# A change to a kernel

A Trainium2 kernel in Tile. Each change is traced through the code before it is run; then its result is given, and at the end why.

## The inputs

From the reference program:

~~~python
D_MODEL = 2048
BATCH = 1
SEQ = 256
DEPTH = 1
DEC_BATCH = 8
DEC_SEQ = 4
PAST_LEN = 256
PAGE_SIZE = 128
HEAD_DIM = 128
SB_HEADS = D_MODEL // (2 * HEAD_DIM)
SB_WIDTH = SB_HEADS * HEAD_DIM
SB_LOGIT_OFFSET = -6.0
MEM_HEADS = 4
MEM_WIDTH = MEM_HEADS * HEAD_DIM
MEM_LEN = 256
CONV_WIDTH = D_MODEL // 4
CONV_TAPS = 31
CONV_HIST = CONV_TAPS - 1
N_BRANCH = 3
D_FF = 4 * D_MODEL
Q_BLOCK = 128
EPS = 1e-6
IN_COLS = 2 * CONV_WIDTH + 3 * SB_WIDTH + MEM_WIDTH + N_BRANCH * D_MODEL
SPLIT_POINTS = (CONV_WIDTH, 2 * CONV_WIDTH, 2 * CONV_WIDTH + SB_WIDTH, 2 * CONV_WIDTH + 2 * SB_WIDTH,
                2 * CONV_WIDTH + 3 * SB_WIDTH, 2 * CONV_WIDTH + 3 * SB_WIDTH + MEM_WIDTH)
kernel_name = 'gated_conformer_stickbreak_memory_decoder_step'
~~~

The reference program's inputs, by name, type and shape:

~~~text
x_prompt: float32 [1, 256, 2048]
x_sample: float32 [8, 4, 2048]
mem_prompt: float32 [1, 256, 2048]
cache_sb_k: float32 [1, 20, 128, 8, 128]
cache_sb_v: float32 [1, 20, 128, 8, 128]
page_table: int32 [8, 2]
state_conv: float32 [1, 8, 30, 512]
cache_mem_k: float32 [1, 8, 256, 4, 128]
cache_mem_v: float32 [1, 8, 256, 4, 128]
g_mix: float32 [1, 2048]
w_in: float32 [1, 2048, 10752]
b_gate: float32 [1, 6144]
w_dw: float32 [1, 31, 512]
b_dw: float32 [1, 512]
g_conv_ln: float32 [1, 512]
b_conv_ln: float32 [1, 512]
w_conv_out: float32 [1, 512, 2048]
g_q_sb: float32 [1, 128]
g_k_sb: float32 [1, 128]
b_sb: float32 [1, 8]
w_sb_out: float32 [1, 1024, 2048]
g_mem: float32 [1, 2048]
w_mem_kv: float32 [1, 2048, 1024]
g_q_mem: float32 [1, 128]
g_k_mem: float32 [1, 128]
w_mem_out: float32 [1, 512, 2048]
w_o: float32 [1, 2048, 2048]
g_mlp: float32 [1, 2048]
w_up: float32 [1, 2048, 8192]
w_down: float32 [1, 8192, 2048]
~~~

## The kernel

This version passes the check below. Parts that the changes do not touch are left out, as marked.

~~~python
from contextlib import ExitStack
import concourse.bass as bass
import concourse.tile as tile
from concourse import mybir
from concourse._compat import with_exitstack
F32 = mybir.dt.float32
F32R = mybir.dt.float32r
I32 = mybir.dt.int32
U16 = mybir.dt.uint16
AF = mybir.ActivationFunctionType
ALU = mybir.AluOpType
AX = mybir.AxisListType
P = 128
D_MODEL = 2048
KT = D_MODEL // P
NP = 256
NB = 8
NQ = 4
NS = NB * NQ
T = NP + NS
SH = 8
MH = 4
HD = 128
ML = 256
MT = ML // P
MW = MH * HD
CW = 512
CT = CW // P
TAPS = 31
HIST = TAPS - 1
D_FF = 8192
EPS = 1e-6
SCALE = HD ** -0.5
SLAB = 8 * P
N_SLABS = 504
C_GMIX, C_GMEM, C_GMLP, C_BGATE = 0, 16, 32, 48
C_WDW = 96
C_BDW = C_WDW + CT * TAPS
C_GLN = C_BDW + CT
C_BLN = C_GLN + CT
C_GQ = C_BLN + CT
C_GK, C_GQM, C_GKM = C_GQ + 1, C_GQ + 2, C_GQ + 3
C_BSB = C_GQ + 4
C_BROW = C_BSB + SH
NCV = C_BROW + 2
K_ID, K_CAUS, K_SNEW = 0, 128, 256
NKM = 288
class Flag:
    def __init__(self):
        self.at = None
class Ask:
    def __init__(self, engine, us, flags=(), late=0.0, **take):
        self.engine, self.us, self.flags, self.late, self.take = engine, us, flags, late, take
class Job:
    def __init__(self, gen, rank, at):
        self.gen, self.rank, self.ready, self.ask, self.engine = gen, rank, at, None, None
class Order:
    HOP = 0.15
    SLACK = {"PE": 0.8, "SP": 0.8, "ACT": 0.1, "DVE": 0.1, "POOL": 0.1}
    def __init__(self, pools):
        self.free = {e: 0.0 for e in ("PE", "DVE", "ACT", "POOL", "SP")}
        self.pools = {p: [0.0] * n for p, n in pools.items()}
        self.jobs = []
        self.now = None
        self.dma = 0.0
        self.idle = {}
    def add(self, gen, rank, at=None):
        job = Job(gen, rank, self.now.ready if at is None and self.now else at or 0.0)
        self.jobs.append(job)
        was, self.now = self.now, job
        self.step(job)
        self.now = was
    def step(self, job):
        try:
            job.ask = next(job.gen)
        except StopIteration:
            self.jobs.remove(job)
    def set(self, flag):
        flag.at = self.now.ready
    def give(self, pool, n=1):
        self.pools[pool] += [self.now.ready] * n
    def landed(self, kb):
        self.dma = max(self.dma, self.now.ready + 1.2) + kb / 340.0
        return self.dma + 0.8
    def run(self):
        while self.jobs:
            best = {}
            for job in self.jobs:
                a = job.ask
                lag = self.HOP + self.SLACK[a.engine]
                t = job.ready + (lag if job.engine not in (None, a.engine) else 0.0)
                if any(f.at is None for f in a.flags):
                    continue
                for f in a.flags:
                    t = max(t, f.at + lag)
                t += a.late
                short = False
                for p, n in a.take.items():
                    times = sorted(self.pools[p])
                    if len(times) < n:
                        short = True
                        break
                    t = max(t, times[n - 1])
                if short:
                    continue
                t = max(t, self.free[a.engine])
                best.setdefault(a.engine, []).append((t, job))
            assert best, [(j.gen.__name__, j.ask.engine, j.ask.take, [f.at for f in j.ask.flags]) for j in self.jobs]
            engine, t0 = min(((e, min(t for t, _ in c)) for e, c in best.items()), key=lambda x: x[1])
            t, job = min((c for c in best[engine] if c[0] <= t0 + 0.02),
                         key=lambda c: (c[1].rank() if callable(c[1].rank) else c[1].rank, c[0]))
            a = job.ask
            for p, n in a.take.items():
                self.pools[p] = sorted(self.pools[p])[n:]
            if engine == "PE":
                k = int(self.free["PE"] // 50)
                self.idle[k] = self.idle.get(k, 0.0) + t - self.free["PE"]
            self.free[engine] = t + a.us
            job.ready, job.engine, self.now = t + a.us, engine, job
            self.step(job)
            self.now = None
def dve(n, *flags, **take):
    return Ask("DVE", 0.155 + n / 950.0, flags, **take)
def act(n, *flags, **take):
    return Ask("ACT", 0.22 + n / 1170.0, flags, **take)
def pool(n, *flags, **take):
    return Ask("POOL", 0.3 + n / 420.0, flags, **take)
def pe(us, *flags, **take):
    return Ask("PE", us, flags, **take)
def sp(*flags, **take):
    return Ask("SP", 0.45, flags, **take)
APART = 320
AHEAD, HOME = 4, 36
PAD = 64
GRP = 32
SHIFT = 5
MM = 0.13
MM_MEM = 0.2267
@with_exitstack
def tile_decoder_step(ctx: ExitStack, tc: tile.TileContext, xT, mem0, memT, wall, cvec, kmat, ptab,
# ... lines 141 to 143 left out
    PS = bass.MemoryType.PSUM
    bufs = {"wr": 4, "w": 4, "a": 75, "t": 11, "k4": 10, "s": 8, "pm": 4, "pa": 3, "pl": 1}
    def open_pool(name, n, space=None):
        if space is None:
            return ctx.enter_context(tc.tile_pool(name=name, bufs=n))
        return ctx.enter_context(tc.tile_pool(name=name, bufs=n, space=space))
# ... lines 150 to 157 left out
    give, add, done = order.give, order.add, order.set
    cnt = [0]
    def tl(p, shape, dt=F32):
        cnt[0] += 1
        return pools[p].tile(shape, dt, tag=p, name=f"{p}_{cnt[0]}")
    def bank(p):
        return tl(p, [P, 512])
    LN_EXP, SIGM = "natural_log_exp_and_others", "sigmoid_and_others"
    table = [LN_EXP]
    def act_fn(tables, out, src, func, **kw):
        if table[0] != tables:
            nc.scalar.preload_act_table_set(tables)
            table[0] = tables
            order.free["ACT"] += 1.3
            if order.now is not None:
                order.now.ready += 1.3
        nc.scalar.activation(out, src, func, **kw)
    nc.scalar.preload_act_table_set(LN_EXP)
    eps = cpool.tile([P, 1], F32, name="eps")
    nc.gpsimd.memset(eps, EPS)
    ones_s = cpool.tile([P, P + T], F32, name="ones_s")
# ... lines 179 to 181 left out
    cv = cpool.tile([P, NCV], F32, name="cv")
    cm = tl("k4", [P, 1024])
    first = cm[:, C_BGATE:C_BGATE + 2 * ML].rearrange("p (k t) -> p k t", k=2)
# ... lines 185 to 189 left out
    km = cpool.tile([P, NKM], F32, name="km")
    pt = cpool.tile([1, 2 * NB], I32, name="pt")
# ... lines 192 to 194 left out
    rx = cpool.tile([P, T], F32, name="rx")
    r2 = rx
    rm = cpool.tile([P, MT], F32, name="rm")
    nm = [cpool.tile([P, MT * MH], F32, name=f"nm{i}") for i in range(4)]
    sm_mx, sm_sum, sm_rc = (cpool.tile([P, 2], F32, name=f"sm{i}") for i in range(3))
    kn = cpool.tile([P, SH, NS], F32, name="kn")
    vs = cpool.tile([P, 4 * NS], F32, name="vs")
    vn = cpool.tile([P, 2, HD], F32, name="vn")
    qs = cpool.tile([P, SH, NS], F32, name="qs")
    def col(c):
        return cv[:, c:c + 1]
    def blocks2(x, n):
        return bass.AP(tensor=x.tensor, offset=x.offset, ap=[list(x.ap[0]), [256, 2], [1, n]])
    def twice(x, n):
        return bass.AP(tensor=x.tensor, offset=x.offset, ap=[list(x.ap[0]), [0, 2], [1, n]])
    class Slab:
        def __init__(self, parts):
            self.parts = parts
            self.landed = [Flag() for _ in range(parts)]
            self.split = [Flag() for _ in range(parts)]
    slabs = [Slab(2 if s < 2 * KT // 2 else 1) for s in range(N_SLABS)]
    at_slab = [0, 0.0]
    def packed(s, c):
        n = c.stop - c.start
        return bass.AP(tensor=wall.tensor, offset=(s * SLAB + c.start) * P, ap=[[n, P], [1, n]])
    def load_slab(s, part):
        sl = slabs[s]
        if part == 0:
            sl.raw = tl("wr", [P, SLAB])
        n = SLAB // sl.parts
        c = slice(part * n, (part + 1) * n)
        nc.sync.dma_start(sl.raw[:, c], packed(s, c))
        sl.landed[part].at = order.landed(n * P * 4 / 1e3)
    def shifted(p, s):
        n = 0 if s < 2 * KT // 2 else SHIFT
        return tl(p, [P, SLAB + PAD], F32R)[:, n:n + SLAB]
    def due(s):
        return at_slab[1] + 2.9 * (s - at_slab[0])
# ... lines 233 to 246 left out
    def sub_part(s, i):
        sl = slabs[s]
        n = SLAB // sl.parts
        yield dve(n, late=Order.HOP + 0.1)
        if i == 0:
            sl.l = shifted("wl", s)
        c = slice(i * n, (i + 1) * n)
        nc.vector.tensor_sub(sl.l[:, c], sl.raw[:, c], sl.h[:, c].bitcast(F32))
        done(sl.split[i])
        if i == sl.parts - 1:
            give("wr")
    def start_slab(s):
        at_slab[:] = [s, order.now.ready]
    class Acts:
        def __init__(self, n=T):
            c = slice(AHEAD, AHEAD + n) if n == T else slice(32, 32 + n)
            self.h, self.l = tl("a", [P, APART], F32R)[:, c], tl("a", [P, APART], F32R)[:, c]
            self.flag = Flag()
# ... lines 265 to 267 left out
    sums_m, sums_x, km_in = Flag(), Flag(), Flag()
    def prep_mem(k2, raw, here):
        for i in range(2):
            if k2 + i == 0:
# ... lines 272 to 291 left out
    def prep_low(a, raw, c, n, flag):
        yield dve(1.17 * n, late=Order.HOP)
        nc.vector.scalar_tensor_tensor(a.l, raw, col(c), a.h.bitcast(F32), op0=ALU.mult, op1=ALU.subtract)
        done(flag)
    def prep_x(k, raw, here, last):
        yield act(T, here, a=2)
        a = hx[k] = Acts()
# ... lines 299 to 312 left out
    def loads():
# ... lines 314 to 351 left out
        for s in range(KT, N_SLABS):
            yield sp(wr=1)
            load_slab(s, 0)
    def rsqrt_of(ss, n, dim, y, a, outs, lanes=slice(0, GRP)):
        ss, y, a = ss[lanes], y[lanes], a[lanes]
        yield act(n)
# ... lines 358 to 363 left out
        nc.vector.scalar_tensor_tensor(a, a, -0.5 / dim, y, op0=ALU.mult, op1=ALU.mult)
        for out, c in outs:
            yield dve(n)
            nc.vector.scalar_tensor_tensor(out, a[:, c], 1.5, y[:, c], op0=ALU.add, op1=ALU.mult)
    def small(n):
        w = tl("t", [P, T])
        return [w[:, i * n:(i + 1) * n] for i in range(4)]
    def lane_sums(src, part):
        n = src.shape[-1]
        yield dve(n)
        nc.vector.reduce_sum(part, src.rearrange("p (b x) -> p b x", x=GRP), axis=AX.X, apply_transpose=True)
    def fold(part):
        for n in (P // 2, P // 4):
            yield dve(part.shape[-1])
            nc.vector.tensor_add(part[:n], part[n:2 * n], part[:n])
    def copies(x):
        return [(x[g * GRP:(g + 1) * GRP], slice(0, x.shape[-1])) for g in range(P // GRP)]
    def widen(out, x):
        yield dve(out.shape[-1])
        x = bass.AP(tensor=x.tensor, offset=x.offset, ap=[list(x.ap[0]), list(x.ap[1]), [0, GRP]])
        nc.vector.transpose(out.rearrange("p (b x) -> p b x", x=GRP), x)
    def column_norm(acc, dim, out):
        yield dve(0, t=1)
        part, y, a, r = small(T // GRP)
        yield from lane_sums(acc, part)
        yield from fold(part)
        yield from rsqrt_of(part, T // GRP, dim, y, a, copies(r))
        yield from widen(out, r)
        give("t")
    def x_norm():
        yield dve(0, sums_x)
        yield from column_norm(x_sum[0], D_MODEL, rx)
        give("t")
        done(rx_done)
    def after(flag, what):
        yield dve(0, flag)
        yield from what()
    def x1_norm():
        yield from column_norm(sq_sum[0], D_MODEL, r2)
        give("t")
        done(r2_done)
    rm_done, rx_done, r2_done = Flag(), Flag(), Flag()
    def mem_norm():
        yield dve(ML, sums_m)
        both = mem_sum[0][:, :ML]
        nc.vector.tensor_add(both, both, mem_sum[0][:, ML:])
        yield dve(0, t=1)
        part, y, a, _ = small(ML // GRP)
        yield from lane_sums(both, part)
        give("s")
        yield from fold(part)
        n = P // GRP
        yield from rsqrt_of(part, ML // GRP, D_MODEL, y, a,
                            [(rm[g * GRP:(g + 1) * GRP], slice(g, ML // GRP, n)) for g in range(n)])
        give("t")
        done(rm_done)
    def planes(x):
        return x.bitcast(U16).rearrange("p (x t) -> p x t", x=2)
    def halves(x):
        return x.bitcast(U16).rearrange("p (t x) -> p x t", x=2)
    def turn(src, n, place, **take):
        yield act(2 * n, **take)
        x, y, out = place()
        nc.scalar.copy(planes(x), halves(src))
        yield sp()
        nc.sync.dma_start_transpose(y.bitcast(U16).rearrange("p (c d) -> p c d", d=P), x.bitcast(U16))
        here = Flag()
        here.at = order.landed(n * P * 4 / 1e3) + 2.0
        yield act(2.75 * n, here)
        nc.scalar.copy(halves(out), planes(y))
        return out
    def chunk(ps, todo, first, last):
        for i, (w, a) in enumerate(todo):
            nc.tensor.matmul(ps, w, a, start=(first and i == 0), stop=(last and i == len(todo) - 1))
    slab_no = [0]
    FULL = [k * P for k in range(8)]
    STEP = 6
    def products(ps, uses, acts, first=True, last=True, n=T):
        s = slab_no[0] - 1
        sl = slabs[s]
        high = [(sl.h, c, a, x) for c, a in zip(uses, acts) for x in (0, 1)]
        low = [(sl.l, c, a, 0) for c, a in zip(uses, acts)]
        todo = high + low
        for i in range(0, len(todo), STEP):
            part = todo[i:i + STEP]
            yield pe(len(part) * MM, *sl.split, *{a.flag for _, _, a, _ in part})
            if i == 0 and first:
                start_slab(s)
            chunk(ps, [(w[:, c:c + P], a.l if x else a.h) for w, c, a, x in part],
                  first and i == 0, last and i + STEP >= len(todo))
    def main_tile(acts, evac, rank=1.0, n_slabs=2):
        yield pe(0.0, pm=1)
        ps = bank("pm")[:, :T]
        for i in range(n_slabs):
            slab_no[0] += 1
            yield from products(ps, FULL, acts[8 * i:8 * i + 8], i == 0, i == n_slabs - 1)
            give("w")
        add(evac(ps), rank)
    vflag, kflag = Flag(), Flag()
    def mem_products():
        yield pe(0.0, pm=4)
        pv, pk = [bank("pm") for _ in range(MT)], [bank("pm") for _ in range(MT)]
        add(mem_values(pv), 1.0)
        add(mem_keys(pk), 0.9)
# ... lines 468 to 470 left out
        for k, x in turns:
            ps, flag = ((pv, vflag), (pk, kflag))[x]
            s = 2 * (k // 2) + x
            sl = slabs[s]
            w = slice(k % 2 * MW, (k % 2 + 1) * MW)
            yield pe(6 * MM_MEM, sl.split[k % 2], hm_in[k])
            if k % 2 == 0:
# ... lines 478 to 480 left out
            if k == 0:
                todo = todo[:2] + todo[4:] + todo[2:4]
            for j, (y, z, m) in enumerate(todo):
                nc.tensor.matmul(ps[m], y[:, m * P:(m + 1) * P], z[:, w],
                                 start=(k == 0 and j < 2), stop=(k == KT - 1 and j in (4, 5)))
            if k % 2:
                give("w")
            if k == KT - 1:
                done(flag)
            if k % 2 and x:
                give("a", 4)
    def conv_products(evacs):
        s0 = slab_no[0]
        slab_no[0] += KT // 2
        yield pe(0.0, pa=2)
        ps = [bank("pa")[:, :T], bank("pa")[:, :T]]
        lead = 3
        turns = [(k2, o) for k2 in range(lead) for o in (0, 1)] + [(k2, o) for k2 in range(lead) for o in (2, 3)]
        turns += [(k2, o) for k2 in range(lead, KT // 2) for o in range(4)]
        for k2, o in turns:
            s = s0 + k2
            sl = slabs[s]
            if len(ps) <= o:
                yield pe(0.0, pm=1)
                ps.append(bank("pm")[:, :T])
            todo = []
            for i in range(2):
                w = slice(i * 512 + o * P, i * 512 + (o + 1) * P)
                todo += [(sl.h, w, "h", 2 * k2 + i), (sl.h, w, "l", 2 * k2 + i)]
            for i in range(2):
                todo.append((sl.l, slice(i * 512 + o * P, i * 512 + (o + 1) * P), "h", 2 * k2 + i))
            yield pe(6 * MM, *sl.split, hx_in[2 * k2], hx_in[2 * k2 + 1])
            if o == 0:
# ... lines 514 to 523 left out
    def mem_values(pv):
        for m in range(MT):
            for i in range(2):
                yield act(ML, vflag, rm_done, a=1)
                v = tl("a", [P, 2 * HD])
                nc.scalar.mul(v, pv[m][:, i * ML:(i + 1) * ML], rm[:, m:m + 1])
                vs = Pair()
                for h in (2 * i, 2 * i + 1):
                    mv[h] = (mv[h] or []) + [vs]
                add(split_mem(vs, v, [mv_done[2 * i + x] for x in range(2 * m)]), 5)
                add(store(oMV[m, :, i * ML:(i + 1) * ML], v), 3)
            give("pm")
    def split_mem(pair, src, flags):
        yield from split(pair, src, ML)
        give("a")
        for f in flags:
            done(f)
    def mem_keys(pk):
# ... lines 542 to 548 left out
        yield act(HD, t=1)
# ... lines 550 to 558 left out
        for m in range(MT):
# ... lines 560 to 563 left out
            nc.vector.tensor_mul(v, v, f)
        def place(m):
            x = tl("s", [P, MW])
            return x, raw[m], x
# ... lines 568 to 581 left out
        give("s", 2)
    def store(dst, src):
        yield sp(late=Order.HOP + Order.SLACK["SP"])
        nc.sync.dma_start(dst, src)
# ... lines 586 to 589 left out
    def evac_lin(j, p):
        def evac(ps):
            yield dve(T, rx_done, a=1)
            lins[j] = tl("a", [P, T])
            nc.vector.tensor_mul(lins[j], ps, rx)
            give(p)
            done(lin_done[j])
        return evac
    def evac_gat(j, p):
        def evac(ps):
            yield dve(T, rx_done, a=1)
            gats[j] = tl("a", [P, T])
            nc.vector.tensor_mul(gats[j], ps, rx)
            give(p)
            yield act(T)
            act_fn(SIGM, gats[j], gats[j], AF.Sigmoid)
            done(gat_done[j])
            add(conv_tile(j), 9 + 0.1 * j)
        return evac
    def conv_tile(j):
        yield sp(lin_done[j], gat_done[j], a=1)
        us = tl("a", [P, NB, HIST + NQ])
        nc.sync.dma_start(us[:, :, 0:HIST], hist[j])
        here = Flag()
        here.at = order.landed(123) + 1.5
        yield pool(HIST, a=1)
# ... lines 616 to 659 left out
        yield dve(0, t=2)
# ... lines 661 to 696 left out
        yield act(T, a=2)
# ... lines 698 to 704 left out
    class Sigmoid:
        def __init__(self):
            self.flag = Flag()
    waiting = {True: [], False: []}
    def sigmoid_of(sig, src, bias=None):
        sig.src, sig.bias = src, bias
        group = waiting[bias is None]
        group.append(sig)
        if len(group) == 4:
            add(sigmoids(group[:]), 1.5)
            group.clear()
    def sigmoids(todo):
        fresh = todo[0].bias is None
        yield Ask("ACT", 0.5 * len(todo), (), Order.HOP, **({"a": len(todo)} if fresh else {}))
        for s in todo:
            s.out = tl("a", [P, T]) if fresh else s.src
            act_fn(SIGM, s.out, s.src, AF.Sigmoid, **({} if fresh else {"bias": s.bias}))
        for s in todo:
            done(s.flag)
    class Norms:
        def __init__(self):
            self.raw, self.sq, self.flag = [None, None], [None, None], Flag()
    def head_squares(two, i, ps):
        yield dve(T, rx_done, t=2 if i else 3)
# ... lines 729 to 737 left out
        if i == 0:
            done(two.flag)
    def head_norms(two, ps, gcols, outs):
        yield from head_squares(two, 1, ps)
        yield dve(0, two.flag)
# ... lines 743 to 752 left out
        give("t", 5)
    def split(a, src, n, flag=None):
        yield act(n, a=a.tiles)
        a.take()
        nc.scalar.copy(a.h[:, :n], src)
        yield dve(n)
        nc.vector.tensor_sub(a.l[:, :n], src, a.h[:, :n].bitcast(F32))
        if flag is not None:
            done(flag)
    class Pair:
        tiles = 2
        def take(self):
            self.h, self.l = tl("a", [P, T], F32R), tl("a", [P, T], F32R)
    class Half:
        tiles = 1
        def take(self):
            x = tl("a", [P, T], F32R)
            self.h, self.l = x[:, :P], x[:, P:2 * P]
    def three(out, x, y, cx, cy, first=True, last=True):
        nc.tensor.matmul(out, x.h[:, cx], y.h[:, cy], start=first, stop=False)
        nc.tensor.matmul(out, x.h[:, cx], y.l[:, cy], start=False, stop=False)
        nc.tensor.matmul(out, x.l[:, cx], y.h[:, cy], start=False, stop=last)
    def softmax_rows(s, blocks, p):
        mx, sm, rc = (x[:, :blocks] for x in (sm_mx, sm_sum, sm_rc))
        yield dve(blocks * ML)
        nc.vector.reduce_max(mx, s.rearrange("p (a m) -> p a m", m=ML), axis=AX.X)
        yield dve(blocks)
        nc.vector.tensor_scalar_mul(mx, mx, -SCALE)
        for a in range(blocks):
            yield act(ML)
            act_fn(LN_EXP, p[:, a * ML:(a + 1) * ML], s[:, a * ML:(a + 1) * ML], AF.Exp,
                   bias=mx[:, a:a + 1], scale=SCALE, accum_out=sm[:, a:a + 1])
        yield dve(blocks)
        nc.vector.reciprocal(rc, sm)
        for a in range(blocks):
            yield act(ML)
            nc.scalar.mul(p[:, a * ML:(a + 1) * ML], p[:, a * ML:(a + 1) * ML], rc[:, a:a + 1])
    omem = [None] * MH
    om_made = [Flag() for _ in range(MH)]
    om_in = [Flag() for _ in range(MH)]
    qm_made = [Flag() for _ in range(MH)]
    qmx = []
    m_two, s_two = [Norms() for _ in range(MH // 2)], [Norms() for _ in range(SH)]
    def mem_head(h):
        def evac(ps):
            if h % 2 == 0:
                yield from head_squares(m_two[h // 2], 0, ps)
                return
            yield from head_norms(m_two[h // 2], ps, (C_GQM, C_GQM),
                                  [lambda q, i=i: add(mem_rest(i, q), 2 + 0.05 * i) for i in (h - 1, h)])
        return evac
    def mem_rest(h, q):
            if h == 0:
                yield pool(1024, k4=1)
                qmx.append(tl("k4", [P, MH, NB, NS]))
                nc.gpsimd.memset(qmx[0], 0.0)
            yield dve(NS, *([qm_made[0]] if h else []))
            spread(nc, qmx[0][:, h:h + 1], q[:, NP:].rearrange("p (h s) -> p h s", h=1))
            done(qm_made[h])
            qq = Pair()
            yield from split(qq, q[:, :NP], NP)
            give("a")
            yield pe(0.71, mk_done[h], *([om_made[h - 1]] if h else []), pa=1, s=1)
            s = bank("pa")
            for a in range(2):
                three(s[:, a * ML:(a + 1) * ML], qq, mk[h], slice(a * P, (a + 1) * P), slice(0, ML))
            give("a", 4)
            p = tl("s", [P, 512])
            yield from softmax_rows(s, 2, p)
            give("pa")
            def place():
                x = tl("s", [P, 512])
                return x, p, x
            x = yield from turn(p, 512, place, s=1)
            give("s")
            yield act(512, s=2)
            w = Pair()
            w.h, w.l = tl("s", [P, 512], F32R), tl("s", [P, 512], F32R)
            x, wh = (y.rearrange("p (i j q) -> p i j q", i=2, j=2) for y in (x, w.h))
            wh = wh.rearrange("p m a q -> p a m q")
            nc.scalar.copy(wh, x)
            yield dve(512)
            nc.vector.tensor_sub(w.l.rearrange("p (m a q) -> p a m q", m=2, a=2), x, wh.bitcast(F32))
            give("s")
            yield pe(0.71, mv_done[h], pa=1)
            o = bank("pa")[:, :NP]
            for m in range(2):
                three(o, mv[h][m], w, slice((h % 2) * HD, (h % 2 + 1) * HD), slice(m * NP, (m + 1) * NP), m == 0, m == 1)
            give("s", 2)
            if h % 2:
                give("a", 4)
            yield act(NP, a=2)
            omem[h] = Acts()
            nc.scalar.copy(omem[h].h[:, :NP], o)
            yield dve(NP)
            nc.vector.tensor_sub(omem[h].l[:, :NP], o, omem[h].h[:, :NP].bitcast(F32))
            give("pa")
            done(om_made[h])
    def out_rows(psum_o, outs, flags):
        yield act(HD, t=1)
        osb = tl("t", [P, T])[:, :HD]
        nc.scalar.copy(osb, psum_o)
        give("pl")
        def place():
            x = tl("t", [P, T])[:, :HD]
            return x, osb, x
        tp = yield from turn(osb, P, place, t=1)
        give("t")
        for h, a in enumerate(outs):
            yield act(NS)
            nc.scalar.copy(a.h[:, NP:], tp[:, h * NS:(h + 1) * NS])
            yield dve(NS)
            nc.vector.tensor_sub(a.l[:, NP:], tp[:, h * NS:(h + 1) * NS], a.h[:, NP:].bitcast(F32))
            done(flags[h])
        give("t")
    def rows_T(x, n, out):
        for m in range(n):
            yield pool(1024, k4=1)
            t = tl("k4", [P, 4, NB, NS])
            nc.gpsimd.memset(t, 0.0)
            out.append(t)
        x = x[:, :n * P]
        def place():
            y = tl("a", [P, T])[:, :n * P]
            return y, x, y
        tp = yield from turn(x, n * P, place, a=1)
        for m in range(n):
            yield dve(P)
            spread(nc, out[m], tp[:, m * P:(m + 1) * P].rearrange("p (h s) -> p h s", h=4))
        give("a")
    def load_tiles(load, tiles, flags, which):
        for b in which:
            yield Ask("SP", 1.05, (pages_in,), k4=1)
            t, kb = load(b)
            tiles.append(t)
            flags[b].at = order.landed(kb) + 1.0
    def mem_tiles(cache, shape):
        def load(b):
            t = tl("k4", shape)
            nc.sync.dma_start(t, cache[b])
            return t, 524
        return load
    pages, pages_in, pt_in = [], Flag(), Flag()
    def read_pages():
        for i in range(2 * NB):
            yield Ask("SP", 0.6, (pt_in,), 2.5)
            pages.append(nc.sync.value_load(pt[0:1, i:i + 1], min_val=0, max_val=kpool.shape[0] - 1))
        done(pages_in)
    def page_tiles(cache, g, spec):
        def load(b):
            t = tl("k4", [P, 2, 4, P])
            for pg in range(2):
                nc.sync.dma_start(t[:, pg], cache[bass.ds(pages[2 * b + pg], 1), g].rearrange(spec))
            return t, 524
        return load
    def sample_values(load, aex, psum, x_T, new, first, cost):
        tiles, flags = [], [Flag() for _ in range(NB)]
        add(load_tiles(load, tiles, flags, range(NB)), 2)
        yield from x_T
        if new is not None:
            yield from new
        yield pe(NB * cost, *flags, pl=1)
        psum.append(bank("pl")[:, :HD])
        if new is not None:
            first(psum[0])
        for b in range(NB):
            for h in range(4):
                for m in range(2):
                    nc.tensor.matmul(psum[0][h * NS:(h + 1) * NS, :], aex[m][:, h, b, :], tiles[b][:, m, h, :],
                                     start=(new is None and b == 0 and m == 0), stop=(b == NB - 1 and m == 1))
            give("k4")
        give("k4", 2)
    def samples():
        tiles, flags = [], [Flag() for _ in range(NB)]
        yield sp(qm_made[0])
        add(load_tiles(mem_tiles(mkc, [P, MH, ML]), tiles, flags, range(NB)), 2)
        yield pe(3.85, *flags, *qm_made, pl=1)
        zm = bank("pl")[:, :ML]
        for b in range(NB):
            for h in range(MH):
                nc.tensor.matmul(zm[h * NS:(h + 1) * NS, :], qmx[0][:, h, b, :], tiles[b][:, h, :],
                                 start=(b == 0), stop=(b == NB - 1))
            give("k4")
        give("k4")
        yield dve(0, *om_made, s=1)
        p = tl("s", [P, 512])[:, :ML]
        yield from softmax_rows(zm, 1, p)
        give("pl")
        aex, om = [], []
        yield from sample_values(mem_tiles(mvc, [P, 2, MH, HD]), aex, om, rows_T(p, 2, aex), None, None, 0.46)
        give("s")
        yield from out_rows(om[0], omem, om_in)
        for g in range(2):
            yield from sb_sample(g)
    def softplus_parts(z, l):
        n = z.shape[-1]
        yield act(n)
        nc.scalar.activation(l, z, AF.Abs)
        yield act(n)
        act_fn(LN_EXP, l, l, AF.Exp, scale=-1.0)
        yield act(n)
        act_fn(LN_EXP, l, l, AF.Ln, bias=1.0)
    osb = [None] * SH
    osb_made = [Flag() for _ in range(SH)]
    osb_in = [Flag() for _ in range(SH)]
    ks, qs_ = [None] * SH, [None] * SH
    k_made, q_made, v_made = ([Flag() for _ in range(SH)] for _ in range(3))
    qx = [None, None]
    qx_made, qs_made = [Flag(), Flag()], [Flag() for _ in range(SH)]
    def sb_key(h):
        def evac(ps):
            yield from head_squares(s_two[h], 0, ps)
        return evac
    def sb_query(h):
        def evac(ps):
            yield from head_norms(s_two[h], ps, (C_GK, C_GQ),
                                  [lambda x: add(key_rest(h, x), 2.2 + 0.05 * h),
                                   lambda x: add(query_rest(h, x), 2.2 + 0.05 * h)])
        return evac
    def key_rest(h, k):
        ks[h] = Pair()
        add(store(oK[h], k), 3)
        yield act(NS)
        nc.scalar.copy(kn[:, h, :], k[:, NP:])
        ks[h].raw = k
        yield from split(ks[h], k[:, :NP], NP, k_made[h])
    def query_rest(h, q):
        qs_[h] = Half()
        qs_[h].raw = q
        yield from split(qs_[h], q[:, P:NP], P, q_made[h])
        yield act(NS)
        nc.scalar.copy(qs[:, h, :], q[:, NP:])
        done(qs_made[h])
    def make_qx(g):
        yield pool(1024, *[q_made[h] for h in range(4 * g, 4 * g + 3)], k4=1)
        qx[g] = tl("k4", [P, 4, NB, NS])
        nc.gpsimd.memset(qx[g], 0.0)
        yield dve(P, *qs_made[4 * g:4 * g + 4])
        spread(nc, qx[g], qs[:, 4 * g:4 * g + 4, :])
        done(qx_made[g])
    def turned(h, v, vt):
        def place():
            x, y = (tl("a", [P, T])[:, :NP] for _ in range(2))
            return x, y, x
        x = yield from turn(v[:, :NP], NP, place, a=2)
        give("a", 2)
        yield from split(vt, x[:, :P], P)
        vt.raw = x[:, P:]
        done(v_made[h])
    def turned_new(g):
        def place():
            x, y = (tl("a", [P, T])[:, :P] for _ in range(2))
            return x, y, vn[:, g, :]
        yield from turn(vs, P, place, a=2)
        give("a", 2)
        done(vn_made[g])
    vn_made = [Flag(), Flag()]
    def sb_head(h):
        def evac(ps):
# ... lines 1012 to 1014 left out
            give("pm")
            for rows in (half if h < 5 else (slice(0, P),)):
                add(store(oV[h][rows], v[rows]), 3)
            yield act(NS, *([vn_made[0]] if h == 4 else []))
            nc.scalar.copy(vs[:, h % 4 * NS:(h % 4 + 1) * NS], v[:, NP:])
            vt = Half()
            add(turned(h, v, vt), 2.25 + 0.05 * h)
            if h % 4 == 3:
                add(turned_new(h // 4), 2.9)
            yield pe(0.54, k_made[h], q_made[h], pa=1, s=3)
            zp = bank("pa")[:, :384]
            nc.tensor.matmul(zp[:, 0:128], qs_[h].raw[:, 0:P], ks[h].raw[:, 0:P], start=True, stop=True)
            three(zp[:, 128:384], qs_[h], ks[h], slice(0, P), slice(0, NP))
            give("a", 5)
            z, l, sp_ = (tl("s", [P, 512]) for _ in range(3))
# ... lines 1030 to 1072 left out
    def sb_sample(g):
        hs = range(4 * g, 4 * g + 4)
        tiles, flags = [], [Flag() for _ in range(NB)]
        add(make_qx(g), 1.9)
        add(load_tiles(page_tiles(kpool, g, "o p h s -> (o p) h s"), tiles, flags, range(NB)), 2)
        yield pe(3.9, qx_made[g], *flags, *[osb_made[h] for h in hs], pl=1)
        zs = bank("pl")[:, :T]
        for i, h in enumerate(hs):
            nc.tensor.matmul(zs[i * NS:(i + 1) * NS, NP:], qs[:, h, :], kn[:, h, :], start=True, stop=True)
        for b in range(NB):
            for i in range(4):
                nc.tensor.matmul(zs[i * NS:(i + 1) * NS, :NP], qx[g][:, i, b, :], tiles[b][:, :, i, :],
                                 start=(b == 0), stop=(b == NB - 1))
            give("k4")
        give("k4")
        yield act(T, s=3)
        z, l, s = (tl("s", [P, 512])[:, :T] for _ in range(3))
        nc.scalar.activation(z, zs, AF.Identity, scale=SCALE, bias=col(C_BROW + g))
        give("pl")
        yield from softplus_parts(z, l)
        yield dve(T)
        nc.vector.scalar_tensor_tensor(s, z, 0.0, l, op0=ALU.max, op1=ALU.add)
        yield dve(NS)
        nc.vector.tensor_mul(s[:, NP:], s[:, NP:], snew)
        yield dve(T)
        nc.vector.scalar_tensor_tensor(z, z, 0.0, l, op0=ALU.min, op1=ALU.subtract)
        yield dve(2 * T)
        nc.vector.tensor_tensor_scan(l[:, ::-1], ones_s[:, P:], s[:, ::-1], 0.0, op0=ALU.mult, op1=ALU.add)
        yield dve(T)
        nc.vector.tensor_sub(z[:, :T - 1], z[:, :T - 1], l[:, 1:])
        give("s", 2)
        yield act(T)
        act_fn(LN_EXP, z, z, AF.Exp)
        yield dve(NS)
        nc.vector.tensor_mul(z[:, NP:], z[:, NP:], snew)
        aex, out, box = [], [], []
        def new_values():
            yield pool(P, t=1)
            e = tl("t", [P, T])[:, :P]
            nc.gpsimd.memset(e, 0.0)
            for i in range(4):
                yield dve(NS)
                c = slice(i * NS, (i + 1) * NS)
                nc.vector.transpose(e[c, c], z[c, NP:T])
            box.append(e)
            yield dve(0, vn_made[g])
        def first(ps):
            nc.tensor.matmul(ps, box[0], vn[:, g, :], start=True, stop=False)
        yield from sample_values(page_tiles(vpool, g, "o p h d -> (o p) h d"), aex, out, rows_T(z, 2, aex),
                                 new_values(), first, 0.53)
        give("s")
        give("t")
        yield from out_rows(out[0], [osb[h] for h in hs], [osb_in[h] for h in hs])
    homes, homes_in = [], Flag()
    class Home:
        def __init__(self, h, l):
            self.h, self.l = h, l
    def make_homes():
        yield sp(*conv_done, *osb_in, k4=bufs["k4"], s=bufs["s"])
        parts = []
        for _ in range(bufs["k4"]):
            x = tl("k4", [P, 1024], F32R)
            parts += [x[:, HOME + i * APART:HOME + i * APART + T] for i in range(3)]
        for _ in range(bufs["s"]):
            parts.append(tl("s", [P, 512], F32R)[:, HOME:HOME + T])
        for j in range(KT):
            homes.append(Home(parts[2 * j], parts[2 * j + 1]))
        done(homes_in)
    gates = {(br, j): Sigmoid() for br in range(3) for j in range(KT)}
    def gate(br, j):
        def evac(ps):
            yield dve(T, rx_done, t=1)
            g = tl("t", [P, T])
            nc.vector.tensor_mul(g, ps, rx)
            give("pm")
            sigmoid_of(gates[br, j], g, col(C_BGATE + br * KT + j))
        return evac
# ... lines 1150 to 1181 left out
    def out_tile(j):
        res = []
        here = Flag()
        def load():
            yield sp(t=1)
            res.append(tl("t", [P, T]))
            nc.sync.dma_start(res[0], xT[:, j, :])
            here.at = order.landed(147) + 1.0
# ... lines 1190 to 1229 left out
    def down_tile(j, last):
        def evac(ps):
            yield dve(T)
            nc.vector.tensor_add(x1[j], x1[j], ps)
            give("pm")
            if last:
                yield sp()
                nc.sync.dma_start(yT[:, j, :], x1[j])
        return evac
    class Late:
        def __init__(self, where, j, flag):
            self.where, self.j = where, j
            self.flag = flag
        @property
        def h(self):
            return self.where[self.j].h
        @property
        def l(self):
            return self.where[self.j].l
    class Later:
        def __init__(self, flag=None):
            self.h = self.l = None
            self.flag = flag or Flag()
    def branch_products(br, acts):
        for j0 in range(0, KT, 4):
            for j in range(j0, j0 + 4):
                yield from main_tile(hx, gate(br, j))
            for j in range(j0, j0 + 4):
# ... lines 1258 to 1260 left out
                yield pe(0.0, pm=1)
                ps = bank("pm")[:, :T]
                if j % 2 == 0:
                    slab_no[0] += 1
# ... lines 1265 to 1268 left out
    def warm_up():
        yield pe(4.2, pa=1)
        junk = bank("pa")
        one = nc.const_aps.tensor(1.0, [P, 512], mybir.dt.bfloat16)
        for n in [512] * 9 + [256]:
            nc.tensor.matmul(junk[:, :n], one[:, :P], one[:, :n], start=True, stop=True)
        give("pa")
    def main():
# ... lines 1277 to 1282 left out
        add(samples(), 2.3)
        for h in range(MH):
            yield from main_tile(hx, mem_head(h), 2 + 0.05 * h)
        for h in range(SH):
            yield from main_tile(hx, sb_key(h), 2.2 + 0.05 * h)
            yield from main_tile(hx, sb_query(h), 2.2 + 0.05 * h)
            yield from main_tile(hx, sb_head(h), 2.2 + 0.05 * h)
        yield from branch_products(2, [Late(omem, h, om_in[h]) for h in range(MH)])
        give("a", 8)
        yield from branch_products(1, [Late(osb, h, osb_in[h]) for h in range(SH)])
        give("a", 16)
        yield from branch_products(0, [Late(cact, j, cact_flags[j]) for j in range(CT)])
        give("a", 40)
        mg = [Late(merged, j, merged_in[j]) for j in range(KT)]
        for j in range(KT):
            load, evac = out_tile(j)
            add(load(), 2)
            yield from main_tile(mg, evac)
        add(after(sums_2, x1_norm), 0.4)
        hh = [Late(h2, j, h2_in[j]) for j in range(KT)]
        for c in range(D_FF // D_MODEL):
            u = [Later() for _ in range(KT)]
            for f in range(KT):
                yield from main_tile(hh, up_tile(u, f))
            for j in range(KT):
                yield from main_tile(u, down_tile(j, c == D_FF // D_MODEL - 1))
    with tc.manual_schedule():
        add(loads(), 1.0)
        add(cast_weights(), lambda: 0 if due(cast_at[0]) - order.free["ACT"] < 6.0 else 4.5)
        add(mem_norm(), 0.6)
        add(x_norm(), 0.6)
        add(main(), 20.0)
        add(conv_norm(), 8.0)
        add(read_pages(), 4.0)
        add(make_homes(), 1.0)
        order.run()
    assert slab_no[0] == wall.shape[0], slab_no
def spread(nc, dst, src):
    flat = dst.rearrange("p h b s -> p h (b s)")
    n = flat.shape[1]
    ap = [list(flat.ap[0]), [NB * NS, n], [NS + NQ, NB], [1, NQ]]
    v = bass.AP(tensor=flat.tensor, offset=flat.offset, ap=ap)
    nc.vector.tensor_copy(v, src.rearrange("p h (b q) -> p h b q", b=NB))
_OUTS = [
    ("yT", (P, KT, T)), ("oK", (SH, P, T)), ("oV", (SH, P, T)),
    ("oCp", (CT, P, HIST)), ("oCs", (CT, P, NB, HIST)), ("oMK", (MH, P, ML)), ("oMV", (MT, P, MW)),
]
def _layout(inp):
    import numpy as np
    a = {k: np.asarray(v) for k, v in inp.items()}
    def feat(x):
        return np.ascontiguousarray(x.T.reshape(-1, P, x.shape[0]).transpose(1, 0, 2))
    def cols(v):
        return v.reshape(-1, P).T
    x = np.concatenate([a["x_prompt"][0], a["x_sample"].reshape(NS, D_MODEL)], 0)
    wall = np.empty((N_SLABS, P, SLAB), np.float32)
    at = [0]
    def put(w, j, r0=0, rows=D_MODEL):
        for half in range(rows // 1024):
            blk = w[r0 + half * 1024:r0 + (half + 1) * 1024, j * P:(j + 1) * P]
            wall[at[0]].reshape(P, 8, P)[:] = blk.reshape(8, P, P).transpose(1, 0, 2)
            at[0] += 1
    def put_pair(w, j):
        blk = w[:, j * P:(j + 2) * P]
        wall[at[0]].reshape(P, 4, 2 * P)[:] = blk.reshape(4, P, 2 * P).transpose(1, 0, 2)
        at[0] += 1
    def put_rows(blk):
        wall[at[0]].reshape(P, 2, 512)[:] = blk.reshape(2, P, 512).transpose(1, 0, 2)
        at[0] += 1
    w_in, w_kv = a["w_in"][0], a["w_mem_kv"][0]
    q0, k0, v0, m0, g0 = 8, 16, 24, 32, 36
    for k2 in range(KT // 2):
        r = slice(2 * k2 * P, (2 * k2 + 2) * P)
        put_rows(w_kv[r, MW:])
        put_rows(w_kv[r, :MW])
    for k2 in range(KT // 2):
        r = slice(2 * k2 * P, (2 * k2 + 2) * P)
        put_rows(np.concatenate([w_in[r, j * P:(j + 1) * P] for j in (0, CT, 1, CT + 1)], 1))
    for j in range(2, CT):
        put(w_in, j)
        put(w_in, CT + j)
    for h in range(MH):
        put(w_in, m0 + h)
    for h in range(SH):
# ... lines 1367 to 1428 left out
def kernel(**inputs):
# ... lines 1430 to 1434 left out
    args = [nc.dram_tensor(f"in_{k}", v.shape, mybir.dt.from_np(v.dtype), kind="ExternalInput").ap()
            for k, v in arrays.items()]
    args += [nc.dram_tensor(f"out_{k}", s, F32, kind="ExternalOutput").ap() for k, s in _OUTS]
# ... lines 1438 to 1442 left out
    def kv(x):
        x = x.transpose(2, 0, 1)
        return x[:NP].reshape(1, 1, NP, SH, HD), x[NP:].reshape(1, NB, NQ, SH, HD)
# ... lines 1446 to 1454 left out
~~~

## The check

Each version is built for the chip and then run in the instruction-level simulator with its race detector on. The run must end, and the outputs must be finite and agree with the reference within bounds. A version can fail by a data race, a semaphore race, a deadlock, NaN or inf, wrong values, a read of memory that it has not written, or a refusal by the build. The simulator fills memory that was never written with NaN and refuses most reads of bytes that still belong to an earlier tile. Tile gives a tile its slot at its first write; tiles of one tag take their slots in the order in which the code first writes them, while other ready work may be reordered; a deadlock over slots is found when the kernel is built.

## Change 1, to the kernel above

~~~diff
--- before.py
+++ after.py
@@ -421,7 +421,7 @@
         return x.bitcast(U16).rearrange("p (x t) -> p x t", x=2)
     def halves(x):
         return x.bitcast(U16).rearrange("p (t x) -> p x t", x=2)
-    def turn(src, n, place, **take):
+    def turn(src, n, place, pick=None, **take):
         yield act(2 * n, **take)
         x, y, out = place()
         nc.scalar.copy(planes(x), halves(src))
@@ -429,6 +429,11 @@
         nc.sync.dma_start_transpose(y.bitcast(U16).rearrange("p (c d) -> p c d", d=P), x.bitcast(U16))
         here = Flag()
         here.at = order.landed(n * P * 4 / 1e3) + 2.0
+        if pick is not None:
+            yield act(2.75 * P + 250, here)
+            for i in range(2):
+                nc.scalar.copy(pick(out, y, i)[0], pick(out, y, i)[1])
+            return out
         yield act(2.75 * n, here)
         nc.scalar.copy(halves(out), planes(y))
         return out
@@ -848,6 +853,29 @@
             nc.vector.tensor_sub(omem[h].l[:, :NP], o, omem[h].h[:, :NP].bitcast(F32))
             give("pa")
             done(om_made[h])
+    def heads_out(tp, outs, flags):
+        for h, a in enumerate(outs):
+            yield act(NS)
+            nc.scalar.copy(a.h[:, NP:], tp[:, h * NS:(h + 1) * NS])
+            yield dve(NS)
+            nc.vector.tensor_sub(a.l[:, NP:], tp[:, h * NS:(h + 1) * NS], a.h[:, NP:].bitcast(F32))
+            done(flags[h])
+    def wide_pick(out, y, i):
+        a = halves(out)[:, i].rearrange("p (h g r) -> p h g r", h=4, g=4)
+        b = planes(y)[:, i].rearrange("p (g h s) -> p h g s", g=4, h=4)[:, :, :, :8]
+        return a, b
+    def out_wide(psum_o, outs, flags):
+        yield act(512, s=1)
+        osb = tl("s", [P, 512])
+        nc.scalar.copy(osb, psum_o)
+        give("pl")
+        def place():
+            x = tl("s", [P, 512])
+            return x, osb, x[:, :P]
+        tp = yield from turn(osb, 512, place, wide_pick, s=1)
+        give("s")
+        yield from heads_out(tp, outs, flags)
+        give("s")
     def out_rows(psum_o, outs, flags):
         yield act(HD, t=1)
         osb = tl("t", [P, T])[:, :HD]
@@ -858,17 +886,12 @@
             return x, osb, x
         tp = yield from turn(osb, P, place, t=1)
         give("t")
-        for h, a in enumerate(outs):
-            yield act(NS)
-            nc.scalar.copy(a.h[:, NP:], tp[:, h * NS:(h + 1) * NS])
-            yield dve(NS)
-            nc.vector.tensor_sub(a.l[:, NP:], tp[:, h * NS:(h + 1) * NS], a.h[:, NP:].bitcast(F32))
-            done(flags[h])
+        yield from heads_out(tp, outs, flags)
         give("t")
-    def rows_T(x, n, out):
+    def rows_T(x, n, out, wide=NS):
         for m in range(n):
-            yield pool(1024, k4=1)
-            t = tl("k4", [P, 4, NB, NS])
+            yield pool(NS * wide, k4=1)
+            t = tl("k4", [P, 4, NB, wide])
             nc.gpsimd.memset(t, 0.0)
             out.append(t)
         x = x[:, :n * P]
@@ -878,7 +901,7 @@
         tp = yield from turn(x, n * P, place, a=1)
         for m in range(n):
             yield dve(P)
-            spread(nc, out[m], tp[:, m * P:(m + 1) * P].rearrange("p (h s) -> p h s", h=4))
+            spread(nc, out[m], tp[:, m * P:(m + 1) * P].rearrange("p (h s) -> p h s", h=4), wide)
         give("a")
     def load_tiles(load, tiles, flags, which):
         for b in which:
@@ -905,21 +928,24 @@
                 nc.sync.dma_start(t[:, pg], cache[bass.ds(pages[2 * b + pg], 1), g].rearrange(spec))
             return t, 524
         return load
-    def sample_values(load, aex, psum, x_T, new, first, cost):
+    def sample_values(load, aex, psum, x_T, new, first, cost, wide=NS):
         tiles, flags = [], [Flag() for _ in range(NB)]
         add(load_tiles(load, tiles, flags, range(NB)), 2)
         yield from x_T
         if new is not None:
             yield from new
         yield pe(NB * cost, *flags, pl=1)
-        psum.append(bank("pl")[:, :HD])
+        per = wide // NQ
+        psum.append(bank("pl")[:, :NB // per * HD])
         if new is not None:
             first(psum[0])
         for b in range(NB):
             for h in range(4):
                 for m in range(2):
-                    nc.tensor.matmul(psum[0][h * NS:(h + 1) * NS, :], aex[m][:, h, b, :], tiles[b][:, m, h, :],
-                                     start=(new is None and b == 0 and m == 0), stop=(b == NB - 1 and m == 1))
+                    nc.tensor.matmul(psum[0][h * NS:h * NS + wide, b // per * HD:(b // per + 1) * HD],
+                                     aex[m][:, h, b, :], tiles[b][:, m, h, :],
+                                     start=(new is None and b % per == 0 and m == 0),
+                                     stop=(b % per == per - 1 and m == 1))
             give("k4")
         give("k4", 2)
     def samples():
@@ -939,9 +965,9 @@
         yield from softmax_rows(zm, 1, p)
         give("pl")
         aex, om = [], []
-        yield from sample_values(mem_tiles(mvc, [P, 2, MH, HD]), aex, om, rows_T(p, 2, aex), None, None, 0.46)
+        yield from sample_values(mem_tiles(mvc, [P, 2, MH, HD]), aex, om, rows_T(p, 2, aex, 8), None, None, 0.38, 8)
         give("s")
-        yield from out_rows(om[0], omem, om_in)
+        yield from out_wide(om[0], omem, om_in)
         for g in range(2):
             yield from sb_sample(g)
     def softplus_parts(z, l):
@@ -1317,12 +1343,19 @@
         add(make_homes(), 1.0)
         order.run()
     assert slab_no[0] == wall.shape[0], slab_no
-def spread(nc, dst, src):
+def spread(nc, dst, src, wide=NS):
     flat = dst.rearrange("p h b s -> p h (b s)")
     n = flat.shape[1]
-    ap = [list(flat.ap[0]), [NB * NS, n], [NS + NQ, NB], [1, NQ]]
-    v = bass.AP(tensor=flat.tensor, offset=flat.offset, ap=ap)
-    nc.vector.tensor_copy(v, src.rearrange("p h (b q) -> p h b q", b=NB))
+    per = wide // NQ
+    if per == NB:
+        ap = [list(flat.ap[0]), [NB * NS, n], [NS + NQ, NB], [1, NQ]]
+        v = bass.AP(tensor=flat.tensor, offset=flat.offset, ap=ap)
+        nc.vector.tensor_copy(v, src.rearrange("p h (b q) -> p h b q", b=NB))
+        return
+    for i in range(per):
+        ap = [list(flat.ap[0]), [NB * wide, n], [per * wide, NB // per], [1, NQ]]
+        v = bass.AP(tensor=flat.tensor, offset=flat.offset + i * (wide + NQ), ap=ap)
+        nc.vector.tensor_copy(v, src.rearrange("p h (g b q) -> p h g b q", b=per, q=NQ)[:, :, :, i])
 _OUTS = [
     ("yT", (P, KT, T)), ("oK", (SH, P, T)), ("oV", (SH, P, T)),
     ("oCp", (CT, P, HIST)), ("oCs", (CT, P, NB, HIST)), ("oMK", (MH, P, ML)), ("oMV", (MT, P, MW)),
~~~

### Trace

1. The diff, hunk by hunk.
- `turn` gains `pick=None`; with it, two scalar copies through `pick(out, y, i)` replace the single `halves(out) <- planes(y)`.
- `heads_out` is the old tail loop of `out_rows`. `wide_pick` builds a pair of U16 views. `out_wide` takes two `s` tiles, frees `pl`, and turns 512 columns.
- `out_rows` calls `heads_out`.
- `rows_T` gets `wide`; its `k4` tile becomes `[P, 4, NB, wide]`, and `spread` receives `wide`.
- `sample_values` gets `wide`, `per = wide // NQ`, a `pl` view of `NB // per * HD` columns, outputs at rows `h * NS:h * NS + wide`, column group `b // per`, and new start/stop conditions.
- `samples` passes 8 for the memory values and calls `out_wide`.
- `spread` gets a branch for `per != NB`.

2. `turn`, other callers. They pass `n`, `place` and at most keyword takes, so `pick` stays None and the old body runs. The new call `turn(osb, 512, place, wide_pick, s=1)` binds `pick` positionally. In `place`, `x` is a fresh `s` tile, `y` is `osb`, and `out` is `x[:, :P]`. The scalar copy fills `x` from `osb`, the DMA reads `x` and writes `osb`, then the picks read `osb` and write `x`. Does a pick overwrite something still being read? Tile tracks the write-after-read on `x` against the DMA and the read-after-write on `osb`, so the chain is ordered.

3. `spread` with `wide=8`. The tile is [128, 4, 8, 8], 256 elements, inside the `k4` slot of 1024. `flat` is [128, 4, 64], `per` is 2.
- i=0: steps [64,4], [16,4], [1,4], offset 0. Samples b=0,2,4,6 land at 16g, which is b*8+0.
- i=1: offset 12. Samples b=1,3,5,7 land at 16g+12, which is b*8+4.
- The last element is 3*64+3*16+12+3 = 255, in bounds.
- The source `"p h (g b q) -> p h g b q"` indexed at `i` has shape [128, 4, 4, 4], equal to the destination's.
The remaining places are zero from `nc.gpsimd.memset(t, 0.0)`, which covers the whole tile first. Tile orders that memset before both copies. Every byte of `aex` is therefore written before the matmuls.

4. The matmul operands. `aex[m][:, h, b, :]` is [128, 8], so M is 8; `tiles[b][:, m, h, :]` is [128, 128]. The output is partitions 32h to 32h+7, columns 128*(b//2) onward. Output starts 0, 32, 64, 96 are legal column tile positions. The view is 8//2*128 = 512 columns, exactly one 2 KiB bank. The shapes agree.

5. Does a start flag spoil another group? Per the Trainium skill's PSUM page, `first_mm` clears the bits of the whole bank for the quadrants written.
- b=0, quadrant h: m=0 starts, m=1 adds.
- b=1: m=0 and m=1 add; m=1 stops group 0.
- b=2: start clears the quadrant's bits, but group 0 is complete and its data stays.
- b=3 ends group 1; b=6 starts group 3, and b=7, m=1 ends it.
Only one group is open per quadrant at a time, and matmuls complete in order. For samples 2g and 2g+1, rows 0-3 and 4-7 add disjoint nonzero weights onto zeros, as intended. No sum is lost.

6. The paged callers keep `wide=NS`: `per` is 8, `b // per` is 0, `b % per == 0` only at b=0 and stop only at b=7. The view is `[:, :128]`. With `first` used, start stays False. That reproduces the old instructions, and `spread` takes its `per == NB` branch.

7. The pick indices. After the transposes, `y` low plane column is 128g + 32h + s, with s the PSUM row within the quadrant. `"p (g h s) -> p h g s"` with `[:, :, :, :8]` gives [128, 4, 4, 8]. The destination is `halves(out)[:, i]`, 128 U16 elements, viewed as (h g r) with r=8: column 32h + 8g + r. With r = 4*(b%2)+q this is 32h + 4b + q, the order `heads_out` slices. Both planes are done (i=0,1). The values selected would be right.

8. Who writes all the bytes that `out_wide` reads? The reading line is `nc.scalar.copy(osb, psum_o)`, with `psum_o = om[0] = bank("pl")[:, :512]`: 128 partitions by 512 columns. The writers of this tile are only the matmuls of step 4. Before the change, `aex[m][:, h, b, :]` had 32 columns, so rows 32h to 32h+31 were all written for columns 0-127. Now M=8 leaves partitions 8-31, 40-63, 72-95 and 104-127 unwritten in every column.

9. Could something else have covered those rows? `first` is None here and `new is None`, so no full-height matmul precedes. There is no memset of the bank. The previous `pl` tile is `zm = bank("pl")[:, :ML]`, written at 32 rows per quadrant over columns 0-255. `pl` has one buffer, so the new tile takes that same slot, and rows 8-31 of columns 0-255 still hold the scores of `zm`, an earlier tile. Columns 256-511 of those rows: no printed earlier user of `pl` writes them (`warm_up` uses `pa`). Does a matmul fill inactive rows of its quadrant? The Trainium skill's PSUM page states that on partitions M up to the next multiple of 32 the bit is set and the data is untouched. So nothing supplies those bytes.

10. Does discarding them later help? `wide_pick` drops s from 8 to 31, so the garbage reaches no output value. The ACT copy from PSUM into `osb` is nevertheless a real read of 96 partitions' unwritten bytes, before the pick. The check refuses most reads of bytes still belonging to an earlier tile and fills never-written ones with NaN. The selection comes two instructions too late.

11. Slots. `out_wide` takes one `s`, then another, and gives two; `samples` gives `p` before it. A hold-and-wait against `sb_head` would need its left-out lines; `sb_head` and `mem_rest` are partly left out, so nothing is concluded. `pl` is given once, after the copy, as before. `k4` counts are unchanged: two `aex` tiles and `give("k4", 2)`.

12. Weighing. The index arithmetic, groups, spread and pick all hold, so wrong values would not arise, and no operand was found illegal. The one fault is certain on every schedule: the full-height read of the `pl` bank after matmuls of eight rows per quadrant. It is met in the memory-attention sample path, at `nc.scalar.copy(osb, psum_o)`. The forecast is a refused read of stale or never-written PSUM.

Verdict before the run: it reads memory that it has not written, or goes out of bounds (chance of passing: 5 in 100).

### Result

The version read memory that it had not written, or went out of bounds.

~~~text
RuntimeError: Attempt to read data for psum tensor pl_608_3723 (id: 55) accessed memory that's potentially conflicting with
  - pl_353_2138 (line 162, id: 23)
~~~

## Trying a fix

Steps 8 to 10 found this fault. `pl_608_3723` is the memory-value bank that `out_wide` copies whole; `pl_353_2138`, allocated on line 162, is the earlier `zm`. Only the written rows may be read, and the rest of `osb` needs zeros before `turn` reads it.

~~~diff
--- before.py
+++ after.py
@@ -866,7 +866,11 @@
         return a, b
     def out_wide(psum_o, outs, flags):
-        yield act(512, s=1)
+        yield pool(512, s=1)
         osb = tl("s", [P, 512])
-        nc.scalar.copy(osb, psum_o)
+        nc.gpsimd.memset(osb, 0.0)
+        for h in range(MH):
+            yield act(512)
+            rows = slice(h * NS, h * NS + 8)
+            nc.scalar.copy(osb[rows], psum_o[rows])
         give("pl")
         def place():
~~~

The four copies read exactly the rows that the eight-column matmuls write, from partitions 0, 32, 64 and 96. The memset fills the other 96 rows of `osb` with zeros, and `wide_pick` drops them after the transposes. The `s` and `pl` counts stay as they were. The risks left are a shifted instruction order meeting a slot wait, and a fault in the wide layout that the refused read hid; both look small. Chance of passing: 88 in 100.

The patched version passed the check.

The pass confirms that the unwritten rows were the fault. The patch cures it: only written rows are read, and `osb` is full before `turn`. The other rows need only be written before that read: zeros are one choice, since `wide_pick` drops them. The wide layout stays, and one copy becomes a memset and four copies. A VectorE memset of the bank in `sample_values` is another place, untested. Naming `zm` as the earlier tile rests on the printed `pl` users and is likely. The patched version was not run on a chip.

## Why change 1 failed

For most reads, a tile's reader may take only what that tile's own writers covered; the check's text says so, and the Trainium skill's PSUM page keeps a matmul from counting as a writer of its inactive rows. Before the change, four outputs of 32 rows covered all 128 partitions of the copy.

On a chip (not run) the stale rows are only copied and transposed, and `wide_pick` keeps `[:, :, :, :8]`. By the code no output would change, so only the checker objects.

The trace in hindsight. The forecast of the trace was right, by the right cause; steps 8 and 9 decided it.

Step 10 has a loose count: "The selection comes two instructions too late". After the read come the `planes(x)` copy, then the transposing DMA; the first pick is the third instruction. Step 11 is wrong to call `mem_rest` partly left out: it is printed in full.

The first result left the index work of steps 3 and 7 open, since the run stopped at the read. The patched version keeps that work, and its outputs agree with the reference within bounds, which bears it out. It also takes two `s` tiles in `out_wide` and met no deadlock, so the slot question of step 11 is answered for that version.

To carry over. When a change narrows a matmul's stationary operand, compare the partitions that all the tile's writers now cover with those that each later read takes. Rows dropped only after that copy still count as read, and a reused slot, of any tag, can leave an earlier tile's bytes in them.
